# A change to a kernel

A Trainium2 kernel in Tile for eight cores. Each change is traced through the code before it is run; then its result is given, and at the end why.

## The inputs

From the reference program:

~~~python
D_MODEL = 1024
BATCH = 1
SEQ = 256
DEPTH = 2
D_MIX = D_MODEL
CONV_CH = D_MIX // 2
SGU_CH = D_MIX - CONV_CH
CONV_GROUPS = 8
SGU_HEADS = 4
SGU_HEAD_DIM = SGU_CH // SGU_HEADS
CONV_WIDTH = 31
CHUNK = 128
D_IN = 2 * CONV_CH + 2 * SGU_CH
D_FF = 2816
N_EXPERTS = 8
TOP_K = 2
N_DENSE = (DEPTH + 1) // 2
N_MOE = DEPTH // 2
EPS = 1e-6
kernel_name = "hybrid_conv_gmlp_moe_block"
_drawn_inputs = setup_float32
def setup_float32(seed: int = 0) -> dict:
    key = jax.random.key(0)
    ks = jax.random.split(key, 24)
    nrm = lambda k, shp, s: jax.random.normal(k, shp, jnp.float32) * s
    L = DEPTH
    return {
        "x": nrm(ks[0], (BATCH, SEQ, D_MODEL), 1.0),
        "norm_mix": 1.0 + nrm(ks[1], (L, D_MODEL), 0.05),
        "w_in": nrm(ks[2], (L, D_MODEL, D_IN), D_MODEL ** -0.5),
        "conv_w": nrm(ks[3], (L, CONV_WIDTH, 1, CONV_CH), CONV_WIDTH ** -0.5),
        "conv_b": nrm(ks[4], (L, CONV_CH), 0.02),
        "conv_ng": 1.0 + nrm(ks[5], (L, CONV_CH), 0.05),
        "conv_nb": nrm(ks[6], (L, CONV_CH), 0.02),
        "sgu_ng": 1.0 + nrm(ks[7], (L, SGU_CH), 0.05),
        "sgu_nb": nrm(ks[8], (L, SGU_CH), 0.02),
        "sgu_w": nrm(ks[9], (L, SGU_HEADS, CHUNK, CHUNK), CHUNK ** -0.5),
        "sgu_b": 1.0 + nrm(ks[10], (L, SGU_HEADS, CHUNK), 0.1),
        "w_out": nrm(ks[11], (L, D_MIX, D_MODEL), D_MIX ** -0.5),
        "norm_ffn": 1.0 + nrm(ks[12], (L, D_MODEL), 0.05),
        "ffn_wg": nrm(ks[13], (N_DENSE, D_MODEL, D_FF), D_MODEL ** -0.5),
        "ffn_wu": nrm(ks[14], (N_DENSE, D_MODEL, D_FF), D_MODEL ** -0.5),
        "ffn_wd": nrm(ks[15], (N_DENSE, D_FF, D_MODEL), D_FF ** -0.5),
        "moe_router": nrm(ks[16], (N_MOE, D_MODEL, N_EXPERTS), D_MODEL ** -0.5),
        "moe_wg": nrm(ks[17], (N_MOE, N_EXPERTS, D_MODEL, D_FF), D_MODEL ** -0.5),
        "moe_wu": nrm(ks[18], (N_MOE, N_EXPERTS, D_MODEL, D_FF), D_MODEL ** -0.5),
        "moe_wd": nrm(ks[19], (N_MOE, N_EXPERTS, D_FF, D_MODEL), D_FF ** -0.5),
        "norm_final": 1.0 + nrm(ks[20], (D_MODEL,), 0.05),
    }
def setup_float32(seed=0):
    import zlib
    import numpy as np
    out = dict(_drawn_inputs(seed))
    spreads = {}
    factors = {'conv_nb': 3.632, 'sgu_nb': 3.929}
    for name, (base, spread) in spreads.items():
        noise = np.random.default_rng([zlib.crc32(name.encode()), seed]).standard_normal(out[name].shape)
        drawn = base * np.exp(spread * noise) if base else spread * noise
        out[name] = __import__('jax').numpy.asarray(drawn.astype(out[name].dtype))
    for name, factor in factors.items():
        out[name] = (out[name] * factor).astype(out[name].dtype)
    return out
def setup_inputs():
    return {k: jnp.asarray(v).astype(jnp.bfloat16) for k, v in setup_float32(0).items()}
~~~

## The kernel

This version passes the check below. Parts that the changes do not touch are left out, as marked.

~~~python
import numpy as np
import concourse.bass as bass
from concourse import mybir
from concourse.masks import make_identity, make_upper_triangular
BF = mybir.dt.bfloat16
F32 = mybir.dt.float32
I32 = mybir.dt.int32
U32 = mybir.dt.uint32
AF = mybir.ActivationFunctionType
OP = mybir.AluOpType
G = [list(range(8))]
EPS = 1e-6
def input_shard_spec():
    c = ("core_a", "core_b", "hbm")
    p = ("core_a", "core_b")
    return {
        "conv_w": (None, None, None, c),
        "conv_b": (None, c),
        "conv_ng": (None, c),
        "conv_nb": (None, c),
        "sgu_ng": (None, c),
        "sgu_nb": (None, c),
# ... lines 23 to 31 left out
def kernel(tc, ins, outs):
    nc = tc.nc
    E = mybir.EngineType
    with tc.manual_schedule(engines={E.PE, E.Activation, E.DVE, E.SP}):
        _body(tc, ins, outs)
def _body(tc, ins, outs):
    nc = tc.nc
    sy, ac, ve, pe, gp = nc.sync, nc.scalar, nc.vector, nc.tensor, nc.gpsimd
    with tc.sbuf_pool(name="const", bufs=1) as cp, tc.sbuf_pool(name="wk", bufs=1) as wk, \
            tc.sbuf_pool(name="wt", bufs=1) as wt, tc.psum_pool(name="ps", bufs=4) as pp, tc.psum_pool(name="pg", bufs=1) as gpool:
        def ps(dt=F32):
            n = 512 if dt == F32 else 1024
            return pp.tile([128, n], dt, name="b")
        gbk = [gpool.tile([128, 512], F32, name=f"g{j}") for j in range(4)]
        gps = [gbk[j // 2][:, (j % 2) * 256:(j % 2) * 256 + 256] for j in range(8)]
        xin = wk.tile([128, 2, 1024], BF, name="xin", tag="A")
        for c in range(2):
            sy.dma_start(out=xin[:, c, :], in_=ins["x"][0][c * 128:(c + 1) * 128, :])
        pid = sy.partition_id()
        win, wou = [], []
        def gate(d, after):
            tc.add_manual_dep(d.ins, after.ins.name, mybir.DependencyInfo(mybir.DependencyClass.Sync, mybir.DependencyReason.DATA), reason="pace")
        def load_win(l, after=None):
            src = ins["w_in"][l].rearrange("(k p) e -> p k e", p=128)
            w = wt.tile([128, 8, 320], BF, name=f"win{l}", tag="win")
            win.append(w)
            oth = (pid // 2) * 2 + (1 - pid % 2)
            for lo, col in ((128, pid * 64 + 512), (0, pid * 64), (64, pid * 64 + 1024), (192, pid * 64 + 1536), (256, oth * 64 + 1536)):
                d = sy.dma_start(out=w[:, :, lo:lo + 64], in_=src[:, :, bass.ds(col, 64)])
                if after is not None:
                    gate(d, after)
                    after = None
        def load_wou(l, after=None):
            wo = wt.tile([128, 1024], BF, name=f"wou{l}", tag="wou")
            wou.append(wo)
            d = sy.dma_start(out=wo[0:64, :], in_=ins["w_out"][l][bass.ds(pid * 64, 64), :])
            if after is not None:
                gate(d, after)
            sy.dma_start(out=wo[64:128, :], in_=ins["w_out"][l][bass.ds(pid * 64 + 512, 64), :])
        load_win(0)
        pv = wk.tile([64, 128], BF, name="pv", tag="nsq")
        ve.memset(pv[:], 0.0)
        pw = wk.tile([64, 128], BF, name="pw", tag="nh0")
        ve.memset(pw[:], 0.0)
        dmy = cp.tile([128, 8], F32, name="dmy")
        ve.memset(dmy[:], 1.0)
        epst = cp.tile([128, 1], F32, name="epst")
        ve.memset(epst[:], EPS)
        cwv = ins["conv_w"][:].rearrange("l j o c -> l j (o c)")
        pn = wk.tile([16, 128], BF, name="pn", tag="mcs")
        ac.dma_start(out=pn[:], in_=ins["norm_mix"][:].rearrange("l (k p) -> (l k) p", p=128))
        ac.dma_start(out=pv[32:63, 0:64], in_=cwv[0])
        ac.dma_start(out=pv[32:47, 64:128], in_=cwv[0, 16:31])
        ac.dma_start(out=pv[16:18, 0:64], in_=ins["conv_b"][:])
        sgw = wk.tile([128, 2, 128], BF, name="sgw")
        sgb = wk.tile([1, 2, 128], BF, name="sgb")
        snb = wk.tile([128, 2, 64], BF, name="snb")
        xow = [wk.tile([32, 512], BF, name=f"xow{x}", tag=f"pay{x}") for x in range(2)]
        rtr = wk.tile([8, 128, 8], BF, name="rtr", tag="ag1A")
        sy.dma_start(out=sgw[:], in_=ins["sgu_w"][:, 0].rearrange("l t s -> t l s"))
        sy.dma_start(out=sgb[:], in_=ins["sgu_b"][:, 0].rearrange("(o l) t -> o l t", o=1))
        sy.dma_start(out=snb[:], in_=ins["sgu_nb"][:].rearrange("(o l) d -> o l d", o=1).broadcast_to([128, 2, 64]))
        sy.dma_start(out=pw[24:26, 0:64], in_=ins["conv_ng"][:])
        sy.dma_start(out=pw[26:28, 0:64], in_=ins["conv_nb"][:])
        sy.dma_start(out=pw[24:26, 64:128], in_=ins["sgu_ng"][:])
        sy.dma_start(out=pw[32:63, 0:64], in_=cwv[1])
        sy.dma_start(out=pw[32:47, 64:128], in_=cwv[1, 16:31])
        sy.dma_start(out=pw[0:16, :], in_=ins["norm_ffn"][:].rearrange("l (k p) -> (l k) p", p=128))
        sy.dma_start(out=pw[16:24, :], in_=ins["norm_final"][:].rearrange("(k p) -> k p", p=128))
        load_wou(0)
        for x in range(2):
            sy.dma_start(out=xow[x][:], in_=ins["x"][0][bass.ds(pid * 32, 32), x * 512:(x + 1) * 512])
        sy.dma_start(out=rtr[:], in_=ins["moe_router"][0].rearrange("(k p) e -> k p e", p=128))
        wg0 = wt.tile([128, 8, 352], BF, name="wg0", tag="wg0")
        wu0 = wt.tile([128, 8, 352], BF, name="wu0", tag="wu0")
        wd0 = wt.tile([128, 3, 1024], BF, name="wd0", tag="wd0")
        sy.dma_start(out=wg0[:], in_=ins["ffn_wg"][0].rearrange("(k p) f -> p k f", p=128))
        sy.dma_start(out=wu0[:], in_=ins["ffn_wu"][0].rearrange("(k p) f -> p k f", p=128))
        sy.dma_start(out=wd0[:, 0:2, :], in_=ins["ffn_wd"][0][0:256].rearrange("(k p) f -> p k f", p=128))
        sy.dma_start(out=wd0[0:96, 2, :], in_=ins["ffn_wd"][0][256:352])
        mwg, mwu, mwd = [], [], [[], []]
        for e in range(2):
            mwg.append(wt.tile([128, 8, 1408], BF, name=f"mwg{e}"))
            mwu.append(wt.tile([128, 8, 1408], BF, name=f"mwu{e}"))
        for q in range(4):
            mwd[0].append(wt.tile([128, 3, 1024], BF, name=f"mwd0_{q}"))
        idn = cp.tile([128, 128], BF, name="idn")
        make_identity(nc, idn[:])
        one = cp.tile([128, 128], BF, name="one")
        gp.memset(one[:], 1.0)
        idf = cp.tile([128, 128], F32, name="idf")
        make_identity(nc, idf[:])
        onef = cp.tile([128, 128], F32, name="onef")
        gp.memset(onef[:], 1.0)
        cpad = wk.tile([128, 286], BF, name="cpad")
        gp.memset(cpad[:], 0.0)
        cen = cp.tile([128, 64], F32, name="cen")
# ... lines 129 to 132 left out
        o64 = cp.tile([64, 64], BF, name="o64")
        gp.memset(o64[:], 1.0 / 64)
        om = cp.tile([128, 128], BF, name="om")
        gp.memset(om[:], 1.0 / 1024)
        upi = cp.tile([128, 128], BF, name="upi")
        make_upper_triangular(nc, upi[:], 1.0, diag=True)
        ups = cp.tile([128, 128], BF, name="ups")
        make_upper_triangular(nc, ups[:], 1.0, diag=False)
        iot = cp.tile([128, 256], BF, name="iot")
        gp.iota(iot[:], pattern=[[1, 256]], base=0, channel_multiplier=0, allow_small_or_imprecise_dtypes=True)
        io8 = cp.tile([32, 8], F32, name="io8")
        gp.iota(io8[:], pattern=[[1, 8]], base=0, channel_multiplier=0, allow_small_or_imprecise_dtypes=True)
        cnti = cp.tile([1, 4], I32, name="cnti")
        def table(f):
            ac.activation(dmy[:, 0:1], dmy[:, 1:2], f)
        def warm(n, bank=0):
            for _ in range(n):
                pe.matmul(gps[bank].rearrange("p (a b) -> p a b", a=2), lhsT=idn[:],
                          rhs=idn[:].unsqueeze(1).broadcast_to([128, 2, 128]), start=True, stop=True)
# ... lines 152 to 162 left out
        def feed(t, after=None):
            first = True
            while moe_q and t >= moe_q[0][0]:
                cost, dst, src = moe_q.pop(0)
                t -= cost
                if isinstance(dst, tuple):
                    e, q, c = dst
                    if e == 1 and q // 3 >= len(mwd[1]):
                        mwd[1].append(wt.tile([128, 3, 1024], BF, name=f"mwd1_{q // 3}", tag=("wg0", "wu0", "wd0", "mwd1_3")[q // 3]))
                    dst = mwd[e][q // 3][:, q % 3, c[0]:c[1]]
                d = sy.dma_start(out=dst, in_=src)
                if after is not None and first:
                    gate(d, after)
                first = False
        def evac(i, out, in_):
            if i % 2 == 0:
                return ve.tensor_copy(out, in_)
            return ac.copy(out, in_)
        def a2a(send, name):
            tg = {"a": "recv0", "c": "recv1", "e": "recv0", "z": "recv1"}[name]
            recv = [wk.tile([128, 8, 128], BF, name=f"recv{name}{x}", tag=f"{tg}{x}") for x in "AB"]
            with tc.collective(replica_groups=G, shared_outs=[r[:] for r in recv], sems=2, stream=name) as cc:
                inc = [cc.remote_dma_broadcast_einops(recv[x][:], send[x][:], remote_sem=cc.sems[x], rearrange="R p S f -> S p R f") for x in range(2)]
                for x in range(2):
                    cc.wait_inc(cc.sems[x], inc[x], acquire=[recv[x][:]])
            return recv
        def allgather(mine, name, kmajor=False):
            tg = {"b": "ag0", "d": "ag1"}[name]
            al = [wk.tile([128, 8, 128], BF, name=f"ag{name}{x}", tag=f"{tg}{x}") for x in "AB"]
# ... lines 192 to 202 left out
        def residual(xold):
            p = [ps(), ps()]
            for x in range(2):
                pe.matmul(p[x][:, 0:128], lhsT=idf[:], rhs=xold[:, x * 128:(x + 1) * 128], start=True, stop=False)
            return p
        def sum_norm(recv, p, g, name, want):
            sq = wk.tile([128, 256], BF, name="sq" + name, tag="nsq")
            xg = wk.tile([128, 8, 32], F32, name="xg" + name, tag="nxg")
# ... lines 211 to 219 left out
            rs = wk.tile([128, 32], F32, name="rs" + name, tag="nrs")
            ac.activation(rs[:], pm[:, 0:32], AF.Abs_reciprocal_sqrt, bias=epst[:])
            h = [wk.tile([128, 128], want, name=f"h{name}{x}", tag=f"nh{x}") for x in range(2)]
# ... lines 223 to 225 left out
            def save():
                xn = wk.tile([128, 256], F32, name="x" + name, tag="xn" + str(int(name) % 2))
                for x in range(2):
                    ve.tensor_copy(xn[:, x * 128:(x + 1) * 128], p[x][:, 0:128])
                return xn
            return save, h
        last = [None]
        def send_tile(name):
            send = [wk.tile([128, 8, 128], BF, name=f"send{name}{x}", tag=f"send{x}") for x in range(2)]
            return send, [t[:].rearrange("p s (k t) -> p k s t", t=32) for t in send]
        def bank(j, i):
            return gps[2 * j + i]
        def evac_bank(j, sv):
            last[0] = evac(j, sv[j // 2][:, 2 * (j % 2):2 * (j % 2) + 2], gbk[j][:].rearrange("p (i s t) -> p i s t", i=2, t=32))
        def mixer(l, hT, hC, R=None, r0=None):
# ... lines 241 to 243 left out
            def mm_g(k):
                pe.matmul(pg[0:64, 0:256], lhsT=w[:, k, 128:192], rhs=hT(k), start=(k == 0), stop=(k == 7))
            def mm_au(k):
                pe.matmul(pau[:, 0:256], lhsT=w[:, k, 0:128], rhs=hT(k), start=(k == 0), stop=(k == 7))
            def mm_v(k, n):
                pe.matmul(pvs[n][:, 0:128], lhsT=hC(k, n), rhs=w[:, k, 192:320], start=(k == 0), stop=(k == 7))
            th = wk.tile([64, 256], F32, name=f"th{l}", tag="mA")
            vg = wk.tile([128, 2, 128], F32, name=f"vg{l}", tag="mB")
            if R is not None:
# ... lines 253 to 258 left out
                pgR = wk.tile([64, 256], F32, name="pgR", tag="mD")
# ... lines 260 to 263 left out
                consts1(0)
# ... lines 265 to 282 left out
            ug = wk.tile([128, 256], F32, name=f"ug{l}", tag="mC")
            if R is not None:
                th2 = wk.tile([64, 256], F32, name="th2", tag="mD")
# ... lines 286 to 290 left out
            else:
# ... lines 292 to 298 left out
            if R is not None:
                post_conv()
            st = wk.tile([128, 2, 6], F32, name=f"st{l}", tag="mst")
            mv = wk.tile([128, 2, 2], F32, name=f"mv{l}", tag="mmv")
            rv = wk.tile([128, 2], F32, name=f"rv{l}", tag="mrv")
            vh = wk.tile([128, 2, 64], BF, name=f"vh{l}", tag="mvh")
# ... lines 305 to 309 left out
            for n in range(2):
                ve.tensor_scalar(out=vh[:, n, :], in0=vg[:, n, 0:64], scalar1=mv[:, n, 0:1], scalar2=rv[:, n:n + 1], op0=OP.subtract, op1=OP.mult)
            psp = ps()
            yT = wk.tile([128, 256], BF, name=f"yT{l}", tag="myT")
            sq = wk.tile([64, 256], BF, name=f"csq{l}", tag="mcs")
            ac.activation(sq[:], pc[0:64, 0:256], AF.Square, bias=bc[l][:])
# ... lines 316 to 320 left out
            rc = wk.tile([64, 256], F32, name=f"rc{l}", tag="mA")
            ac.activation(rc[:], pvv[0:64, 0:256], AF.Abs_reciprocal_sqrt, bias=epst[0:64, :])
            t2 = wk.tile([128, 2, 128], F32, name=f"t2{l}", tag="mB")
# ... lines 324 to 327 left out
            tt = wk.tile([64, 256], F32, name=f"tt{l}", tag="mD")
# ... lines 329 to 337 left out
        table(AF.Abs_reciprocal_sqrt)
        warm(4)
        ssq = wk.tile([128, 2], F32, name="ssq")
        junk = wk.tile([128, 2, 1024], BF, name="junk", tag="B")
        for c in range(2):
            ac.activation(junk[:, c, :], xin[:, c, :], AF.Square, accum_out=ssq[:, c:c + 1])
        r0 = wk.tile([128, 2], F32, name="r0")
        ac.activation(r0[:], ssq[:], AF.Abs_reciprocal_sqrt, bias=epst[:], scale=1.0 / 1024)
        table(AF.Gelu)
        par = cp.tile([128, 64], F32, name="par")
        par2 = cp.tile([128, 64], F32, name="par2")
        gffn = [par2[:, 0:8], par2[:, 8:16]]
        gfin = par2[:, 16:24]
        hT0 = wk.tile([128, 8, 256], BF, name="hT0", tag="C")
        parn = cp.tile([128, 16], F32, name="parn")
        gmix = [parn[:, 0:8], parn[:, 8:16]]
# ... lines 354 to 356 left out
        for c in range(2):
            p = ps(BF)
            for k in range(8):
                pe.transpose(p[:, k * 128:(k + 1) * 128], xin[:, c, k * 128:(k + 1) * 128], idn[:])
            if c == 0:
                ppv = gps[2].bitcast(BF)
                pe.transpose(ppv[:, 0:64], pv[:], idn[0:64, 0:64])
            ve.tensor_tensor(out=hT0[:, :, c * 128:(c + 1) * 128], in0=p[:].rearrange("p (k t) -> p k t", k=8),
                             in1=gmix[0].unsqueeze(2).broadcast_to([128, 8, 128]), op=OP.mult)
        ve.tensor_copy(par[:], ppv[:, 0:64])
        dg = wk.tile([128, 2, 128], F32, name="dg", tag="nxg")
        for n in range(2):
            ve.tensor_scalar(out=dg[:, n, :], in0=idn[:], scalar1=r0[:, n:n + 1], scalar2=None, op0=OP.mult)
        warm(4)
        cw = [cp.tile([128, 16, 64], BF, name=f"cw{l}") for l in range(2)]
        bc = [cp.tile([64, 1], F32, name=f"bc{l}") for l in range(2)]
        wsT = [cp.tile([128, 128], BF, name=f"wsT{l}") for l in range(2)]
        Bt = [cp.tile([128, 128], F32, name=f"Bt{l}") for l in range(2)]
        def build_cw(l):
            eng = gp
            eng.tensor_tensor(out=cw[l][:], in0=cen[:].unsqueeze(1).broadcast_to([128, 16, 64]),
                              in1=(par, par2)[l][:, 32:48].unsqueeze(2).broadcast_to([128, 16, 64]), op=OP.mult)
        def consts0(l):
            cb = cp.tile([64, 1], BF, name=f"cbb{l}")
            ve.tensor_copy(cb[:], par[0:64, 16 + l:17 + l])
            pb = gps[7]
            pe.matmul(pb[0:64, 0:1], lhsT=o64[:], rhs=cb[:], start=True, stop=True)
            ve.tensor_tensor(out=bc[l][:], in0=par[0:64, 16 + l:17 + l], in1=pb[0:64, 0:1], op=OP.subtract)
        def consts1(l):
            pt = gps[2].bitcast(BF)
            pe.transpose(pt[:, 0:128], sgw[:, l, :], idn[:])
            ve.tensor_tensor(out=wsT[l][:], in0=pt[:, 0:128], in1=upi[:], op=OP.mult)
        def consts2(l):
            pB = gps[3]
            pe.matmul(pB[64:128, 0:128], lhsT=snb[:, l, :], rhs=wsT[l][:], start=True, stop=False)
            pe.matmul(pB[64:128, 0:128], lhsT=one[0:1, 0:64], rhs=sgb[0:1, l, :], start=False, stop=True)
            ve.tensor_copy(Bt[l][64:128, :], pB[64:128, 0:128])
        consts0(0)
        build_cw(0)
        Rb = wk.tile([128, 256], F32, name="Rb", tag="xn1")
        def bcast_r():
            pR = gps[4]
            for n in range(2):
                pe.matmul(pR[:, n * 128:(n + 1) * 128], lhsT=onef[:], rhs=dg[:, n, :], start=True, stop=True)
            return pR
        def post_conv():
            consts2(0)
            ppw = gps[6].bitcast(BF)
            pe.transpose(ppw[:, 0:64], pw[:], idn[0:64, 0:64])
            ve.tensor_copy(par2[:], ppw[:, 0:64])
# ... lines 407 to 412 left out
        xT = wk.tile([128, 256], F32, name="xT0", tag="xn0")
        ve.tensor_copy(xT[:], pxo[:, 0:256])
        rtf = cp.tile([128, 8, 8], F32, name="rtf")
# ... lines 416 to 430 left out
        consts1(1)
        consts2(1)
        warm(12)
        act = wk.tile([128, 3, 256], BF, name="act0")
        kk = [128, 128, 96]
        def gu(f, pq, k0, k1):
            m = kk[f]
            for u, wsrc in enumerate((wg0, wu0)):
                for k in range(k0, k1):
                    pe.matmul(pq[u][0:m, 0:256], lhsT=wsrc[:, k, f * 128:f * 128 + m], rhs=a1[k // 4][:, k % 4], start=(k == 0), stop=(k == 7))
        def glu(f, pq):
            m = kk[f]
            sg = wk.tile([128, 256], F32, name=f"sg{f}", tag=f"sgm{f}")
            ac.activation(sg[0:m, :], pq[0][0:m, 0:256], AF.Silu)
            ve.tensor_tensor(out=act[0:m, f, :], in0=sg[0:m, :], in1=pq[1][0:m, 0:256], op=OP.mult)
# ... lines 446 to 454 left out
        send, sv = send_tile("f")
        def down(j, i, q):
            k = 2 * j + i
            pe.matmul(bank(j, i), lhsT=wd0[0:kk[q], q, k * 128:(k + 1) * 128], rhs=act[0:kk[q], q, :], start=(q == 0), stop=(q == 2))
# ... lines 459 to 487 left out
        h3b = wk.tile([128, 256], BF, name="h3b")
# ... lines 489 to 493 left out
        pth = ps(BF)
        for k in range(8):
            pe.transpose(pth[0:32, k * 128:(k + 1) * 128], h3b[:, k * 32:(k + 1) * 32], idn[:])
        pay = [wk.tile([32, 512], BF, name=f"pay{x}", tag=f"pay{x}") for x in range(2)]
        lg = wk.tile([32, 8], F32, name="lg")
        ve.tensor_copy(lg[:], pl[0:32, 0:8])
        m8 = wk.tile([32, 8], F32, name="m8")
        ve.max(m8[:], lg[:])
        dl = wk.tile([32, 4], F32, name="dl")
        ve.tensor_tensor(out=dl[:, 0:1], in0=m8[:, 1:2], in1=m8[:, 0:1], op=OP.subtract)
        ac.activation(dl[:, 1:2], dl[:, 0:1], AF.Tanh, scale=0.5)
        ac.copy(pay[0][:], pth[0:32, 0:512])
        ac.copy(pay[1][:], pth[0:32, 512:1024])
        i8 = wk.tile([32, 8], U32, name="i8")
        ve.max_index(i8[:], m8[:], lg[:])
        ve.tensor_copy(dl[:, 2:4], i8[:, 0:2])
        oh = wk.tile([32, 4, 8], F32, name="oh")
        for q in range(2):
            ve.tensor_scalar(out=oh[:, q, :], in0=io8[:], scalar1=dl[:, 2 + q:3 + q], scalar2=0.5, op0=OP.is_equal, op1=OP.mult)
        ve.tensor_tensor(out=oh[:, 2, :], in0=oh[:, 0, :], in1=oh[:, 1, :], op=OP.add)
        ve.tensor_tensor(out=oh[:, 3, :], in0=oh[:, 1, :], in1=oh[:, 0, :], op=OP.subtract)
        gd = wk.tile([32, 8], BF, name="gd")
        ig = ve.scalar_tensor_tensor(out=gd[:], in0=oh[:, 3, :], scalar=dl[:, 1:2], in1=oh[:, 2, :], op0=OP.mult, op1=OP.add)
        x3 = sv3()
        hall = [wk.tile([128, 2, 512], BF, name=f"hall{x}", tag=f"ag1{x}") for x in "AB"]
        gall = wk.tile([128, 2, 8], BF, name="gall")
# ... lines 520 to 527 left out
        warm(20)
        vpid = ve.partition_id()
        gt = wk.tile([128, 2, 2], F32, name="gt")
        ve.tensor_copy(gt[:], gall[:, :, bass.ds((vpid // 2) * 2, 2)])
        mb = wk.tile([128, 2, 2], BF, name="mb")
        ve.tensor_scalar(out=mb[:], in0=gt[:], scalar1=0.0, scalar2=None, op0=OP.is_gt)
        mf = wk.tile([128, 2, 2], F32, name="mf")
        ve.tensor_scalar(out=mf[:], in0=gt[:], scalar1=0.0, scalar2=None, op0=OP.is_gt)
        pk = ps()
# ... lines 537 to 542 left out
        po = wk.tile([128, 6], F32, name="po")
        ve.tensor_copy(po[:], pk[:, 0:6])
        cnt = wk.tile([1, 4], I32, name="cnt")
        ve.tensor_scalar(out=cnt[0:1, 0:2], in0=po[0:1, 4:6], scalar1=64.0, scalar2=None, op0=OP.max)
        P = wk.tile([128, 2, 2, 256], BF, name="P", tag="send0")
        PG = wk.tile([128, 2, 2, 256], BF, name="PG", tag="send1")
        for e in range(2):
            for c in range(2):
                ve.tensor_scalar(out=P[:, c, e, :], in0=iot[:], scalar1=po[:, 2 * c + e:2 * c + e + 1], scalar2=mf[:, c, e:e + 1], op0=OP.is_equal, op1=OP.mult)
        n2 = wk.tile([1, 2], F32, name="n2")
        ve.tensor_scalar(out=n2[:], in0=po[0:1, 4:6], scalar1=128.5, scalar2=255.0, op0=OP.is_gt, op1=OP.mult)
        ve.tensor_scalar(out=cnt[0:1, 2:4], in0=n2[:], scalar1=1.0, scalar2=None, op0=OP.add)
        nE = {}
        def load_n(e):
            for eng in (pe, ac, ve):
                rg = eng.value_load(cnt[0:1, e:e + 1], min_val=64, max_val=256)
                eng.move_shape([eng.shape_register(e)], [[(1, rg)]])
                nE[(eng, e)] = eng.shape_register(e)
        def load_b2():
            for e in range(2):
                rg = pe.value_load(cnt[0:1, 2 + e:3 + e], min_val=1, max_val=256)
                pe.move_shape([pe.shape_register(4 + e)], [[(1, rg)]])
                nE[("b2", e)] = pe.shape_register(4 + e)
        load_n(0)
        hse = [wk.tile([128, 8, 256], BF, name="hs0", tag="A"), wk.tile([128, 8, 256], BF, name="hs1", tag="B")]
        sgt = []
        for i in range(3):
            t = wk.tile([128, 256], F32, name=f"sgm{i}", tag=f"sgm{i}")
            gp.memset(t[:], 0.0)
            sgt.append(t)
        ys = [[wk.tile([128, 1024], BF, name=f"ys{e}{x}", tag=("ag0", "recv0")[e] + x) for x in "AB"] for e in range(2)]
        def dyn_copy(i, e, out, in_):
            if i % 2 == 0:
                ve.tensor_copy(out.shape_from_register(nE[(ve, e)]), in_.shape_from_register(nE[(ve, e)]))
            else:
                ac.activation(out.shape_from_register(nE[(ac, e)]), in_.shape_from_register(nE[(ac, e)]), AF.Copy)
        def gather(e):
            r = nE[(pe, e)]
            for j in range(4):
                p = ps()
                for i in range(2):
                    k = 2 * j + i
                    for c in range(2):
                        pe.matmul(p[:, i * 256:(i + 1) * 256].shape_from_register(r), lhsT=hall[k // 4][:, c, (k % 4) * 128:(k % 4) * 128 + 128],
                                  rhs=P[:, c, e, :].shape_from_register(r), start=(c == 0), stop=(c == 1))
                for i in range(2):
                    dyn_copy(i, e, hse[e][:, 2 * j + i, :], p[:, i * 256:(i + 1) * 256])
        aTs = [wk.tile([128, 11, 256], BF, name=f"aT{e}", tag="C" if e == 0 else "Cx") for e in range(1)]
        def gate_up(e, f, aT):
            r = nE[(pe, e)]
            p = [gps[2 * (f % 4)], gps[2 * (f % 4) + 1]]
            for u, wsrc in enumerate((mwg[e], mwu[e])):
                for k in range(8):
                    pe.matmul(p[u].shape_from_register(r), lhsT=wsrc[:, k, f * 128:(f + 1) * 128],
                              rhs=hse[e][:, k, :].shape_from_register(r), start=(k == 0), stop=(k == 7))
            sg = sgt[f % 3]
            ac.activation(sg[:].shape_from_register(nE[(ac, e)]), p[0].shape_from_register(nE[(ac, e)]), AF.Silu)
            ve.tensor_tensor(out=aT[:, f, :], in0=sg[:], in1=p[1], op=OP.mult)
        Gm = wk.tile([128, 2, 2, 256], BF, name="Gm")
        def build_pg():
            for e in range(2):
                for c in range(2):
                    ve.tensor_scalar(out=PG[:, c, e, :], in0=P[:, c, e, :], scalar1=gt[:, c, e:e + 1], scalar2=None, op0=OP.mult)
        def build_g():
            for e in range(2):
                p = ps(BF)
                for b in range(2):
                    for c in range(2):
                        pe.transpose(p[:, b * 256 + c * 128:b * 256 + c * 128 + 128], PG[:, c, e, b * 128:(b + 1) * 128], idn[:])
                for b in range(2):
                    evac(b, Gm[:, e, b, :].rearrange("p (q c) -> p c q", c=2), p[:, b * 256:(b + 1) * 256].rearrange("p (c q) -> p c q", c=2))
        def down_e(e, aT):
            r = nE[(pe, e)]
            yd = wk.tile([128, 8, 256], BF, name=f"yd{e}", tag="A" if e == 0 else "B")
            for j in range(4):
                for i in range(2):
                    k = 2 * j + i
                    for f in range(11):
                        pe.matmul(bank(j, i).shape_from_register(r), lhsT=mwd[e][f // 3][:, f % 3, k * 128:(k + 1) * 128],
                                  rhs=aT[:, f, :].shape_from_register(r), start=(f == 0), stop=(f == 10))
                evac(j, yd[:, 2 * j:2 * j + 2, :], gbk[j][:].rearrange("p (i t) -> p i t", i=2))
            return yd
        def slotmajor(e, b, yd):
            p = ps(BF)
            for k in range(8):
                pe.transpose(p[:, k * 128:(k + 1) * 128], yd[:, k, b * 128:(b + 1) * 128], idn[:])
            ve.tensor_copy(ys[e][b][:, 0:512], p[:, 0:512])
            ac.copy(ys[e][b][:, 512:1024], p[:, 512:1024])
        def comb(e, b, j, i, first, last):
            k = 2 * j + i
            o, q = bank(j, i), Gm[:, e, b, :]
            if b == 1:
                o = o.shape_from_register(nE[("b2", e)])
                q = q.shape_from_register(nE[("b2", e)])
            pe.matmul(o, lhsT=ys[e][b][:, k * 128:(k + 1) * 128], rhs=q, start=first, stop=last)
        gather(0)
        aT = aTs[0]
# ... lines 640 to 647 left out
        yd0 = down_e(0, aT)
        aT = wk.tile([128, 11, 256], BF, name="aT1", tag="C")
        for f in range(11):
            gate_up(1, f, aT)
            if f == 1:
                slotmajor(0, 0, yd0)
            if f == 3:
                slotmajor(0, 1, yd0)
        yd1 = down_e(1, aT)
        load_b2()
        send, sv = send_tile("z")
        for j in range(4):
            comb(0, 0, j, 0, True, False)
            comb(0, 1, j, 0, False, False)
        slotmajor(1, 0, yd1)
        slotmajor(1, 1, yd1)
        for j in range(4):
            comb(1, 0, j, 0, False, False)
            comb(1, 1, j, 0, False, True)
            comb(0, 0, j, 1, True, False)
            comb(0, 1, j, 1, False, False)
            comb(1, 0, j, 1, False, False)
            comb(1, 1, j, 1, False, True)
            evac_bank(j, sv)
# ... lines 672 to 676 left out
        fin = [wk.tile([32, 512], BF, name=f"fin{x}", tag=f"pay{x}") for x in range(2)]
        fall = [wk.tile([128, 2, 512], BF, name=f"fall{x}", tag=f"ag0{x}") for x in "AB"]
# ... lines 679 to 690 left out
~~~

## The check

Each version is built for the chip and then run in the instruction-level simulator with its race detector on. The run must end, and the outputs must be finite and agree with the reference within bounds. A version can fail by a data race, a semaphore race, a deadlock, NaN or inf, wrong values, a read of memory that it has not written, or a refusal by the build. The simulator fills memory that was never written with NaN and refuses most reads of bytes that still belong to an earlier tile. Tile gives a tile its slot at its first write; tiles of one tag take their slots in the order in which the code first writes them, while other ready work may be reordered; a deadlock over slots is found when the kernel is built. The race detector takes semaphore waits and drains, with what follows from them, as order. Queue order serves between TensorE's matmuls and transposes, except in the row-tile case below; on another engine it does not order a compute instruction's write after an earlier compute instruction's read, whatever the distance. It also counts as data races, when nothing orders them, two engines on one PSUM bank and 32-partition quadrant, reads included; two matmuls from different row tiles of one tiling mode into one bank and quadrant; and two Pool instructions in which different Q7 cores both read or both write the same 16 partitions, the cores being counted from each operand's start partition. A wait on an engine's compute instruction covers its earlier compute instructions. Most reads of SBUF or PSUM bytes last written under another tensor's name are refused, padding included.

## Change 1, to the kernel above

~~~diff
--- before.py
+++ after.py
@@ -48,6 +48,8 @@
         for c in range(2):
             sy.dma_start(out=xin[:, c, :], in_=ins["x"][0][c * 128:(c + 1) * 128, :])
         pid = sy.partition_id()
+        vpid = ve.partition_id()
+        voff = (vpid % 2) * 64
         win, wou = [], []
         def gate(d, after):
             tc.add_manual_dep(d.ins, after.ins.name, mybir.DependencyInfo(mybir.DependencyClass.Sync, mybir.DependencyReason.DATA), reason="pace")
@@ -55,9 +57,8 @@
             src = ins["w_in"][l].rearrange("(k p) e -> p k e", p=128)
             w = wt.tile([128, 8, 320], BF, name=f"win{l}", tag="win")
             win.append(w)
-            oth = (pid // 2) * 2 + (1 - pid % 2)
-            for lo, col in ((128, pid * 64 + 512), (0, pid * 64), (64, pid * 64 + 1024), (192, pid * 64 + 1536), (256, oth * 64 + 1536)):
-                d = sy.dma_start(out=w[:, :, lo:lo + 64], in_=src[:, :, bass.ds(col, 64)])
+            for lo, col, m in ((128, pid * 64 + 512, 64), (0, pid * 64, 64), (64, pid * 64 + 1024, 64), (192, (pid // 2) * 128 + 1536, 128)):
+                d = sy.dma_start(out=w[:, :, lo:lo + m], in_=src[:, :, bass.ds(col, m)])
                 if after is not None:
                     gate(d, after)
                     after = None
@@ -80,6 +81,7 @@
         cwv = ins["conv_w"][:].rearrange("l j o c -> l j (o c)")
         pn = wk.tile([16, 128], BF, name="pn", tag="mcs")
         ac.dma_start(out=pn[:], in_=ins["norm_mix"][:].rearrange("l (k p) -> (l k) p", p=128))
+        ac.activation(dmy[:, 0:1], dmy[:, 1:2], AF.Abs_reciprocal_sqrt)
         ac.dma_start(out=pv[32:63, 0:64], in_=cwv[0])
         ac.dma_start(out=pv[32:47, 64:128], in_=cwv[0, 16:31])
         ac.dma_start(out=pv[16:18, 0:64], in_=ins["conv_b"][:])
@@ -88,25 +90,27 @@
         snb = wk.tile([128, 2, 64], BF, name="snb")
         xow = [wk.tile([32, 512], BF, name=f"xow{x}", tag=f"pay{x}") for x in range(2)]
         rtr = wk.tile([8, 128, 8], BF, name="rtr", tag="ag1A")
+        wg0 = wt.tile([128, 8, 352], BF, name="wg0", tag="wg0")
+        wu0 = wt.tile([128, 8, 352], BF, name="wu0", tag="wu0")
+        wd0 = wt.tile([128, 3, 1024], BF, name="wd0", tag="wd0")
         sy.dma_start(out=sgw[:], in_=ins["sgu_w"][:, 0].rearrange("l t s -> t l s"))
         sy.dma_start(out=sgb[:], in_=ins["sgu_b"][:, 0].rearrange("(o l) t -> o l t", o=1))
         sy.dma_start(out=snb[:], in_=ins["sgu_nb"][:].rearrange("(o l) d -> o l d", o=1).broadcast_to([128, 2, 64]))
+        load_wou(0)
+        sy.dma_start(out=wg0[:, 0:4], in_=ins["ffn_wg"][0][0:512].rearrange("(k p) f -> p k f", p=128))
         sy.dma_start(out=pw[24:26, 0:64], in_=ins["conv_ng"][:])
         sy.dma_start(out=pw[26:28, 0:64], in_=ins["conv_nb"][:])
+        sy.dma_start(out=wg0[:, 4:8], in_=ins["ffn_wg"][0][512:1024].rearrange("(k p) f -> p k f", p=128))
         sy.dma_start(out=pw[24:26, 64:128], in_=ins["sgu_ng"][:])
         sy.dma_start(out=pw[32:63, 0:64], in_=cwv[1])
+        sy.dma_start(out=wu0[:, 0:4], in_=ins["ffn_wu"][0][0:512].rearrange("(k p) f -> p k f", p=128))
         sy.dma_start(out=pw[32:47, 64:128], in_=cwv[1, 16:31])
         sy.dma_start(out=pw[0:16, :], in_=ins["norm_ffn"][:].rearrange("l (k p) -> (l k) p", p=128))
         sy.dma_start(out=pw[16:24, :], in_=ins["norm_final"][:].rearrange("(k p) -> k p", p=128))
-        load_wou(0)
+        sy.dma_start(out=wu0[:, 4:8], in_=ins["ffn_wu"][0][512:1024].rearrange("(k p) f -> p k f", p=128))
         for x in range(2):
             sy.dma_start(out=xow[x][:], in_=ins["x"][0][bass.ds(pid * 32, 32), x * 512:(x + 1) * 512])
         sy.dma_start(out=rtr[:], in_=ins["moe_router"][0].rearrange("(k p) e -> k p e", p=128))
-        wg0 = wt.tile([128, 8, 352], BF, name="wg0", tag="wg0")
-        wu0 = wt.tile([128, 8, 352], BF, name="wu0", tag="wu0")
-        wd0 = wt.tile([128, 3, 1024], BF, name="wd0", tag="wd0")
-        sy.dma_start(out=wg0[:], in_=ins["ffn_wg"][0].rearrange("(k p) f -> p k f", p=128))
-        sy.dma_start(out=wu0[:], in_=ins["ffn_wu"][0].rearrange("(k p) f -> p k f", p=128))
         sy.dma_start(out=wd0[:, 0:2, :], in_=ins["ffn_wd"][0][0:256].rearrange("(k p) f -> p k f", p=128))
         sy.dma_start(out=wd0[0:96, 2, :], in_=ins["ffn_wd"][0][256:352])
         mwg, mwu, mwd = [], [], [[], []]
@@ -261,7 +265,7 @@
                 ac.activation(th[:], pgR[:], AF.Tanh, scale=0.5)
                 for k in range(8):
                     mm_au(k)
-                consts1(0)
+                wst0 = consts1(0)
                 for n in range(2):
                     for k in range(8):
                         mm_v(k, n)
@@ -288,6 +292,7 @@
                 ve.tensor_tensor(out=cpad[64:128, 14:270], in0=th2[:], in1=pau[0:64, 0:256], op=OP.mult)
                 ve.tensor_tensor(out=ug[64:128, :], in0=pau[64:128, 0:256], in1=Rb[64:128, :], op=OP.mult)
                 ac.activation(ug[64:128, :], ug[64:128, :], AF.Gelu)
+                wst0()
             else:
                 ve.scalar_tensor_tensor(out=cpad[0:64, 30:286], in0=th[:], scalar=1.0, in1=pau[0:64, 0:256], op0=OP.add, op1=OP.mult)
                 ve.scalar_tensor_tensor(out=cpad[64:128, 14:270], in0=th[:], scalar=1.0, in1=pau[0:64, 0:256], op0=OP.add, op1=OP.mult)
@@ -296,8 +301,6 @@
             pc = ps()
             for j in range(16):
                 pe.matmul(pc[0:64, 0:256], lhsT=cw[l][:, j, :], rhs=cpad[:, j:j + 256], start=(j == 0), stop=(j == 15))
-            if R is not None:
-                post_conv()
             st = wk.tile([128, 2, 6], F32, name=f"st{l}", tag="mst")
             mv = wk.tile([128, 2, 2], F32, name=f"mv{l}", tag="mmv")
             rv = wk.tile([128, 2], F32, name=f"rv{l}", tag="mrv")
@@ -307,12 +310,16 @@
             for n in range(2):
                 ve.bn_aggr(mv[:, n, :], st[:, n, :])
             ac.activation(rv[:], mv[:, :, 1], AF.Abs_reciprocal_sqrt, bias=epst[:])
+            if R is not None:
+                consts0(0)
+            sq = wk.tile([64, 256], BF, name=f"csq{l}", tag="mcs")
+            ac.activation(sq[:], pc[0:64, 0:256], AF.Square, bias=bc[l][:])
             for n in range(2):
-                ve.tensor_scalar(out=vh[:, n, :], in0=vg[:, n, 0:64], scalar1=mv[:, n, 0:1], scalar2=rv[:, n:n + 1], op0=OP.subtract, op1=OP.mult)
+                ve.tensor_scalar(out=vh[:, n, :], in0=vg[:, n, bass.ds(voff, 64)], scalar1=mv[:, n, 0:1], scalar2=rv[:, n:n + 1], op0=OP.subtract, op1=OP.mult)
+            if R is not None:
+                post_conv()
             psp = ps()
             yT = wk.tile([128, 256], BF, name=f"yT{l}", tag="myT")
-            sq = wk.tile([64, 256], BF, name=f"csq{l}", tag="mcs")
-            ac.activation(sq[:], pc[0:64, 0:256], AF.Square, bias=bc[l][:])
             pvv = ps()
             pe.matmul(pvv[0:64, 0:256], lhsT=o64[:], rhs=sq[:], start=True, stop=True)
             for n in range(2):
@@ -335,7 +342,6 @@
                 evac_bank(j, sv)
             table(AF.Abs_reciprocal_sqrt)
             return send
-        table(AF.Abs_reciprocal_sqrt)
         warm(4)
         ssq = wk.tile([128, 2], F32, name="ssq")
         junk = wk.tile([128, 2, 1024], BF, name="junk", tag="B")
@@ -355,18 +361,19 @@
         pe.transpose(ppn[:, 0:16], pn[:], idn[0:16, 0:16])
         ve.tensor_copy(parn[:], ppn[:, 0:16])
         for c in range(2):
-            p = ps(BF)
-            for k in range(8):
-                pe.transpose(p[:, k * 128:(k + 1) * 128], xin[:, c, k * 128:(k + 1) * 128], idn[:])
-            if c == 0:
-                ppv = gps[2].bitcast(BF)
-                pe.transpose(ppv[:, 0:64], pv[:], idn[0:64, 0:64])
-            ve.tensor_tensor(out=hT0[:, :, c * 128:(c + 1) * 128], in0=p[:].rearrange("p (k t) -> p k t", k=8),
-                             in1=gmix[0].unsqueeze(2).broadcast_to([128, 8, 128]), op=OP.mult)
-        ve.tensor_copy(par[:], ppv[:, 0:64])
+            for x in range(2):
+                p = ps(BF)
+                for k in range(4):
+                    pe.transpose(p[:, k * 128:(k + 1) * 128], xin[:, c, (4 * x + k) * 128:(4 * x + k + 1) * 128], idn[:])
+                if c == 0 and x == 1:
+                    ppv = gps[2].bitcast(BF)
+                    pe.transpose(ppv[:, 0:64], pv[:], idn[0:64, 0:64])
+                ve.tensor_tensor(out=hT0[:, 4 * x:4 * x + 4, c * 128:(c + 1) * 128], in0=p[:, 0:512].rearrange("p (k t) -> p k t", k=4),
+                                 in1=gmix[0][:, 4 * x:4 * x + 4].unsqueeze(2).broadcast_to([128, 4, 128]), op=OP.mult)
         dg = wk.tile([128, 2, 128], F32, name="dg", tag="nxg")
         for n in range(2):
             ve.tensor_scalar(out=dg[:, n, :], in0=idn[:], scalar1=r0[:, n:n + 1], scalar2=None, op0=OP.mult)
+        ve.tensor_copy(par[:], ppv[:, 0:64])
         warm(4)
         cw = [cp.tile([128, 16, 64], BF, name=f"cw{l}") for l in range(2)]
         bc = [cp.tile([64, 1], F32, name=f"bc{l}") for l in range(2)]
@@ -376,22 +383,23 @@
             eng = gp
             eng.tensor_tensor(out=cw[l][:], in0=cen[:].unsqueeze(1).broadcast_to([128, 16, 64]),
                               in1=(par, par2)[l][:, 32:48].unsqueeze(2).broadcast_to([128, 16, 64]), op=OP.mult)
+        cbs = [cp.tile([64, 1], BF, name=f"cbb{l}") for l in range(2)]
+        for l in range(2):
+            ve.tensor_copy(cbs[l][:], par[0:64, 16 + l:17 + l])
         def consts0(l):
-            cb = cp.tile([64, 1], BF, name=f"cbb{l}")
-            ve.tensor_copy(cb[:], par[0:64, 16 + l:17 + l])
+            cb = cbs[l]
             pb = gps[7]
             pe.matmul(pb[0:64, 0:1], lhsT=o64[:], rhs=cb[:], start=True, stop=True)
             ve.tensor_tensor(out=bc[l][:], in0=par[0:64, 16 + l:17 + l], in1=pb[0:64, 0:1], op=OP.subtract)
         def consts1(l):
             pt = gps[2].bitcast(BF)
             pe.transpose(pt[:, 0:128], sgw[:, l, :], idn[:])
-            ve.tensor_tensor(out=wsT[l][:], in0=pt[:, 0:128], in1=upi[:], op=OP.mult)
+            return lambda: ve.tensor_tensor(out=wsT[l][:], in0=pt[:, 0:128], in1=upi[:], op=OP.mult)
         def consts2(l):
             pB = gps[3]
             pe.matmul(pB[64:128, 0:128], lhsT=snb[:, l, :], rhs=wsT[l][:], start=True, stop=False)
             pe.matmul(pB[64:128, 0:128], lhsT=one[0:1, 0:64], rhs=sgb[0:1, l, :], start=False, stop=True)
             ve.tensor_copy(Bt[l][64:128, :], pB[64:128, 0:128])
-        consts0(0)
         build_cw(0)
         Rb = wk.tile([128, 256], F32, name="Rb", tag="xn1")
         def bcast_r():
@@ -428,7 +436,7 @@
         load_wou(1, last[0])
         feed(9.5)
         consts0(1)
-        consts1(1)
+        consts1(1)()
         consts2(1)
         warm(12)
         act = wk.tile([128, 3, 256], BF, name="act0")
@@ -501,19 +509,19 @@
         ve.max(m8[:], lg[:])
         dl = wk.tile([32, 4], F32, name="dl")
         ve.tensor_tensor(out=dl[:, 0:1], in0=m8[:, 1:2], in1=m8[:, 0:1], op=OP.subtract)
+        ac.copy(pay[0][:], pth[0:32, 0:512])
         ac.activation(dl[:, 1:2], dl[:, 0:1], AF.Tanh, scale=0.5)
-        ac.copy(pay[0][:], pth[0:32, 0:512])
         ac.copy(pay[1][:], pth[0:32, 512:1024])
         i8 = wk.tile([32, 8], U32, name="i8")
         ve.max_index(i8[:], m8[:], lg[:])
-        ve.tensor_copy(dl[:, 2:4], i8[:, 0:2])
-        oh = wk.tile([32, 4, 8], F32, name="oh")
+        oh = wk.tile([32, 2, 8], F32, name="oh")
+        ve.tensor_tensor(out=oh[:], in0=io8[:].unsqueeze(1).broadcast_to([32, 2, 8]), in1=i8[:, 0:2].unsqueeze(2).broadcast_to([32, 2, 8]), op=OP.is_equal)
         for q in range(2):
-            ve.tensor_scalar(out=oh[:, q, :], in0=io8[:], scalar1=dl[:, 2 + q:3 + q], scalar2=0.5, op0=OP.is_equal, op1=OP.mult)
-        ve.tensor_tensor(out=oh[:, 2, :], in0=oh[:, 0, :], in1=oh[:, 1, :], op=OP.add)
-        ve.tensor_tensor(out=oh[:, 3, :], in0=oh[:, 1, :], in1=oh[:, 0, :], op=OP.subtract)
+            ve.tensor_scalar(out=dl[:, 2 + q:3 + q], in0=dl[:, 1:2], scalar1=(-0.5, 0.5)[q], scalar2=0.5, op0=OP.mult, op1=OP.add)
+        gd0 = wk.tile([32, 8], F32, name="gd0")
+        ve.tensor_scalar(out=gd0[:], in0=oh[:, 0, :], scalar1=dl[:, 2:3], scalar2=None, op0=OP.mult)
         gd = wk.tile([32, 8], BF, name="gd")
-        ig = ve.scalar_tensor_tensor(out=gd[:], in0=oh[:, 3, :], scalar=dl[:, 1:2], in1=oh[:, 2, :], op0=OP.mult, op1=OP.add)
+        ig = ve.scalar_tensor_tensor(out=gd[:], in0=oh[:, 1, :], scalar=dl[:, 3:4], in1=gd0[:], op0=OP.mult, op1=OP.add)
         x3 = sv3()
         hall = [wk.tile([128, 2, 512], BF, name=f"hall{x}", tag=f"ag1{x}") for x in "AB"]
         gall = wk.tile([128, 2, 8], BF, name="gall")
@@ -525,14 +533,14 @@
             for x, t in enumerate((hall[0], gall, hall[1])):
                 cc.wait_inc(cc.sems[x], inc[x], acquire=[t[:]])
         feed(100, ig)
-        warm(20)
-        vpid = ve.partition_id()
+        warm(10)
+        gsl = gall[:, :, bass.ds((vpid // 2) * 2, 2)]
+        mb = wk.tile([128, 2, 2], BF, name="mb")
+        ve.tensor_scalar(out=mb[:], in0=gsl, scalar1=0.0, scalar2=None, op0=OP.is_gt)
+        mf = wk.tile([128, 2, 2], F32, name="mf")
+        ve.tensor_scalar(out=mf[:], in0=gsl, scalar1=0.0, scalar2=None, op0=OP.is_gt)
         gt = wk.tile([128, 2, 2], F32, name="gt")
-        ve.tensor_copy(gt[:], gall[:, :, bass.ds((vpid // 2) * 2, 2)])
-        mb = wk.tile([128, 2, 2], BF, name="mb")
-        ve.tensor_scalar(out=mb[:], in0=gt[:], scalar1=0.0, scalar2=None, op0=OP.is_gt)
-        mf = wk.tile([128, 2, 2], F32, name="mf")
-        ve.tensor_scalar(out=mf[:], in0=gt[:], scalar1=0.0, scalar2=None, op0=OP.is_gt)
+        ve.tensor_copy(gt[:], gsl)
         pk = ps()
         pe.matmul(pk[:, 4:6], lhsT=one[:], rhs=mb[:, 0, :], start=True, stop=False)
         pe.matmul(pk[:, 4:6], lhsT=one[:], rhs=mb[:, 1, :], start=False, stop=True)
@@ -540,18 +548,12 @@
         pe.matmul(pk[:, 2:4], lhsT=ups[:], rhs=mb[:, 1, :], start=True, stop=False)
         pe.matmul(pk[:, 2:4], lhsT=one[:], rhs=mb[:, 0, :], start=False, stop=True)
         warm(5)
+        cnt = wk.tile([1, 4], I32, name="cnt")
+        ve.tensor_scalar(out=cnt[0:1, 0:2], in0=pk[0:1, 4:6], scalar1=64.0, scalar2=None, op0=OP.max)
         po = wk.tile([128, 6], F32, name="po")
         ve.tensor_copy(po[:], pk[:, 0:6])
-        cnt = wk.tile([1, 4], I32, name="cnt")
-        ve.tensor_scalar(out=cnt[0:1, 0:2], in0=po[0:1, 4:6], scalar1=64.0, scalar2=None, op0=OP.max)
         P = wk.tile([128, 2, 2, 256], BF, name="P", tag="send0")
         PG = wk.tile([128, 2, 2, 256], BF, name="PG", tag="send1")
-        for e in range(2):
-            for c in range(2):
-                ve.tensor_scalar(out=P[:, c, e, :], in0=iot[:], scalar1=po[:, 2 * c + e:2 * c + e + 1], scalar2=mf[:, c, e:e + 1], op0=OP.is_equal, op1=OP.mult)
-        n2 = wk.tile([1, 2], F32, name="n2")
-        ve.tensor_scalar(out=n2[:], in0=po[0:1, 4:6], scalar1=128.5, scalar2=255.0, op0=OP.is_gt, op1=OP.mult)
-        ve.tensor_scalar(out=cnt[0:1, 2:4], in0=n2[:], scalar1=1.0, scalar2=None, op0=OP.add)
         nE = {}
         def load_n(e):
             for eng in (pe, ac, ve):
@@ -560,9 +562,14 @@
                 nE[(eng, e)] = eng.shape_register(e)
         def load_b2():
             for e in range(2):
-                rg = pe.value_load(cnt[0:1, 2 + e:3 + e], min_val=1, max_val=256)
-                pe.move_shape([pe.shape_register(4 + e)], [[(1, rg)]])
-                nE[("b2", e)] = pe.shape_register(4 + e)
+                for eng in (pe, ac):
+                    rg = eng.value_load(cnt[0:1, 2 + e:3 + e], min_val=1, max_val=256)
+                    eng.move_shape([eng.shape_register(4 + e)], [[(1, rg)]])
+                    nE[(eng, "b2", e)] = eng.shape_register(4 + e)
+        def build_p(e):
+            for c in range(2):
+                ve.tensor_scalar(out=P[:, c, e, :], in0=iot[:], scalar1=po[:, 2 * c + e:2 * c + e + 1], scalar2=mf[:, c, e:e + 1], op0=OP.is_equal, op1=OP.mult)
+        build_p(0)
         load_n(0)
         hse = [wk.tile([128, 8, 256], BF, name="hs0", tag="A"), wk.tile([128, 8, 256], BF, name="hs1", tag="B")]
         sgt = []
@@ -571,6 +578,8 @@
             gp.memset(t[:], 0.0)
             sgt.append(t)
         ys = [[wk.tile([128, 1024], BF, name=f"ys{e}{x}", tag=("ag0", "recv0")[e] + x) for x in "AB"] for e in range(2)]
+        for e in range(2):
+            gp.memset(ys[e][1][:], 0.0)
         def dyn_copy(i, e, out, in_):
             if i % 2 == 0:
                 ve.tensor_copy(out.shape_from_register(nE[(ve, e)]), in_.shape_from_register(nE[(ve, e)]))
@@ -611,31 +620,41 @@
                         pe.transpose(p[:, b * 256 + c * 128:b * 256 + c * 128 + 128], PG[:, c, e, b * 128:(b + 1) * 128], idn[:])
                 for b in range(2):
                     evac(b, Gm[:, e, b, :].rearrange("p (q c) -> p c q", c=2), p[:, b * 256:(b + 1) * 256].rearrange("p (c q) -> p c q", c=2))
-        def down_e(e, aT):
+        def down_j(e, aT, yd, j):
             r = nE[(pe, e)]
-            yd = wk.tile([128, 8, 256], BF, name=f"yd{e}", tag="A" if e == 0 else "B")
-            for j in range(4):
+            for i in range(2):
+                k = 2 * j + i
+                for f in range(11):
+                    pe.matmul(bank(j, i).shape_from_register(r), lhsT=mwd[e][f // 3][:, f % 3, k * 128:(k + 1) * 128],
+                              rhs=aT[:, f, :].shape_from_register(r), start=(f == 0), stop=(f == 10))
+            evac(j, yd[:, 2 * j:2 * j + 2, :], gbk[j][:].rearrange("p (i t) -> p i t", i=2))
+        def slotmajor(e, j, yd):
+            for b in range(2):
+                p = ps(BF)
                 for i in range(2):
-                    k = 2 * j + i
-                    for f in range(11):
-                        pe.matmul(bank(j, i).shape_from_register(r), lhsT=mwd[e][f // 3][:, f % 3, k * 128:(k + 1) * 128],
-                                  rhs=aT[:, f, :].shape_from_register(r), start=(f == 0), stop=(f == 10))
-                evac(j, yd[:, 2 * j:2 * j + 2, :], gbk[j][:].rearrange("p (i t) -> p i t", i=2))
-            return yd
-        def slotmajor(e, b, yd):
-            p = ps(BF)
-            for k in range(8):
-                pe.transpose(p[:, k * 128:(k + 1) * 128], yd[:, k, b * 128:(b + 1) * 128], idn[:])
-            ve.tensor_copy(ys[e][b][:, 0:512], p[:, 0:512])
-            ac.copy(ys[e][b][:, 512:1024], p[:, 512:1024])
-        def comb(e, b, j, i, first, last):
-            k = 2 * j + i
-            o, q = bank(j, i), Gm[:, e, b, :]
+                    pe.transpose(p[:, i * 128:(i + 1) * 128], yd[:, 2 * j + i, b * 128:(b + 1) * 128], idn[:])
+                o, q = ys[e][b][:, j * 256:(j + 1) * 256], p[:, 0:256]
+                if b == 0:
+                    ve.tensor_copy(o, q)
+                else:
+                    r = nE[(ac, "b2", e)]
+                    ac.activation(o.shape_from_register(r), q.shape_from_register(r), AF.Copy)
+        def comb(e, b, o, k, first, last):
+            q = Gm[:, e, b, :]
             if b == 1:
-                o = o.shape_from_register(nE[("b2", e)])
-                q = q.shape_from_register(nE[("b2", e)])
+                o = o.shape_from_register(nE[(pe, "b2", e)])
+                q = q.shape_from_register(nE[(pe, "b2", e)])
             pe.matmul(o, lhsT=ys[e][b][:, k * 128:(k + 1) * 128], rhs=q, start=first, stop=last)
+        def comb_k(o, k):
+            comb(0, 0, o, k, True, False)
+            comb(0, 1, o, k, False, False)
+            comb(1, 0, o, k, False, False)
+            comb(1, 1, o, k, False, True)
         gather(0)
+        build_p(1)
+        n2 = wk.tile([1, 2], F32, name="n2")
+        ve.tensor_scalar(out=n2[:], in0=po[0:1, 4:6], scalar1=128.5, scalar2=255.0, op0=OP.is_gt, op1=OP.mult)
+        ve.tensor_scalar(out=cnt[0:1, 2:4], in0=n2[:], scalar1=1.0, scalar2=None, op0=OP.add)
         aT = aTs[0]
         for f in range(11):
             gate_up(0, f, aT)
@@ -645,30 +664,36 @@
                 build_g()
         load_n(1)
         gather(1)
-        yd0 = down_e(0, aT)
+        yd0 = wk.tile([128, 8, 256], BF, name="yd0", tag="A")
+        for j in range(4):
+            down_j(0, aT, yd0, j)
+        load_b2()
         aT = wk.tile([128, 11, 256], BF, name="aT1", tag="C")
         for f in range(11):
             gate_up(1, f, aT)
-            if f == 1:
-                slotmajor(0, 0, yd0)
-            if f == 3:
-                slotmajor(0, 1, yd0)
-        yd1 = down_e(1, aT)
-        load_b2()
+            if 1 <= f <= 4:
+                slotmajor(0, f - 1, yd0)
         send, sv = send_tile("z")
-        for j in range(4):
-            comb(0, 0, j, 0, True, False)
-            comb(0, 1, j, 0, False, False)
+        yd1 = wk.tile([128, 8, 256], BF, name="yd1", tag="B")
+        def comb_j(j):
+            for i in range(2):
+                comb_k(bank(j, i), 2 * j + i)
+            if j < 3:
+                evac_bank(j, sv)
+        down_j(1, aT, yd1, 0)
+        down_j(1, aT, yd1, 1)
         slotmajor(1, 0, yd1)
+        down_j(1, aT, yd1, 2)
         slotmajor(1, 1, yd1)
-        for j in range(4):
-            comb(1, 0, j, 0, False, False)
-            comb(1, 1, j, 0, False, True)
-            comb(0, 0, j, 1, True, False)
-            comb(0, 1, j, 1, False, False)
-            comb(1, 0, j, 1, False, False)
-            comb(1, 1, j, 1, False, True)
-            evac_bank(j, sv)
+        comb_j(0)
+        down_j(1, aT, yd1, 3)
+        slotmajor(1, 2, yd1)
+        comb_j(1)
+        comb_j(2)
+        slotmajor(1, 3, yd1)
+        for i in range(2):
+            comb_k(gbk[3 * (1 - i)][:, 0:256], 6 + i)
+            evac(i, sv[1][:, 2 + i], gbk[3 * (1 - i)][:, 0:256].rearrange("p (s t) -> p s t", t=32))
         table(AF.Abs_reciprocal_sqrt)
         recv = a2a(send, "z")
         pr = residual(x3)
~~~

### Trace

1. Hunks in order.
 - `vpid`, `voff` are taken early on the Vector queue.
 - `load_win`: columns 192:320 become one 128-wide copy.
 - The `Abs_reciprocal_sqrt` table touch moves among the Scalar DMAs.
 - `wg0`/`wu0` loads are split in halves; `load_wou(0)` moves earlier.
 - `consts1` returns its Vector half as a closure, called as `wst0()` after the Gelu.
 - `consts0(0)`, `sq` and `post_conv` move around `vh`; `vh` reads `vg` at `voff`.
 - hT0 is built in four tiles of 512 columns; the `par` copy follows `dg`; `cbs` is made ahead.
 - Router gate: `oh` has two planes, plus `gd0`.
 - `gsl` feeds `mb`, `mf`, `gt`; `cnt` is read from `pk`; `P` is built per expert.
 - `load_b2` also loads Scalar registers; `ys[e][1]` is zeroed on Pool.
 - `down_j`, `slotmajor`, `comb_k` are interleaved; the last two blocks use banks 3 and 0.

2. w_in columns. For pid 5 the old pieces were `pid*64+1536` = 1856 at 192 and the partner's 1792 at 256. The new copy starts at (5//2)*128+1536 = 1792, 128 wide, so pid 5's own half sits at 64 in `vg`. `voff = (vpid % 2) * 64` = 64, which matches. For pid 4, voff is 0. The last pid ends at 1920+128 = 2048 = D_IN. Statistics over all 128 do not depend on order. The lines that fill `vg` are left out; the visible `mm_v` still uses `w[:, k, 192:320]`.

3. Split loads. 0:512 fills k 0..3 and 512:1024 fills 4..7 of both tiles; nothing is left unwritten. `dmy` is set by `ve.memset` before the early activation reads it.

4. hT0. x=0 covers k 0..3, x=1 covers 4..7; `p[:, 0:512]` is exactly the four transposes, so no unwritten half is read. `ppv` in gps[2] (bank 1) is read by the `par` copy after `dg`; the visible `warm(4)` calls write bank 0. `cbs` reads columns 16 and 17 of `par` after that copy, and `build_cw(0)` follows it too.

5. Does the delayed `wst0()` lose `pt`? `pt` is gps[2], bank 1. Between them the printed PE work is `mm_v` into `pvs`, whose allocation is left out; no printed line writes gps[2] there. The next printed bank 1 user, `consts2(0)`, sits in `post_conv` after `wst0()`, and its `wsT[0]` is written by then.

6. Does the moved `consts0(0)` starve `sq` or form a cycle? Scalar: `rv`, then `sq`. Vector: `bn_aggr`, then the `bc[0]` subtraction, then `vh`. PE: conv, then the 64-row matmul into gps[7]. `sq` needs `bc[0]`, which needs only that matmul and `par`; `vh` needs `rv`. No back edge. In bank 3, `ppw` then lands in gps[6] with K=64 from partition 0, the same row tile as `o64`, so queue order serves, and Tile serializes the Vector read of that bank. `Bt[0]` and `par2` are still written before the code after `psp`; the readers there are left out.

7. Router. dl[1] = t = tanh((m1-m0)/2). Old: 0.5(oh0+oh1)+0.5t(oh1-oh0). New: dl[2] = 0.5-0.5t multiplies oh0, and dl[3] = 0.5+0.5t multiplies oh1. Equal. `i8` is U32 against fp32 `io8`; the Trainium skill says the Vector engine converts integer operands, exact below 2^24, and indices are 0..7. The step-0 broadcasts are inputs only. Closed by `scalar=dl[:, 3:4], in1=gd0[:]`.

8. Counts. `pk[0:1, 4:6]` is one PSUM input and its group has ended; later groups in the bank clear only bits. `cnt[0:1, 0:2]` precedes `load_n(0)`. `cnt[0:1, 2:4]` is written after gather(0), before `load_b2()`, which stands after expert 0's down. gather(0) needs `P[:, :, 0]`, from `build_p(0)`; gather(1) and `build_pg` come after `build_p(1)`.

9. `slotmajor` with b=1 and a count of 128 or less: r=1, so the Scalar engine writes column 0 of each 256-column block. The comb reads 128-column weights from `ys[e][1]`. Who wrote the others? `gp.memset(ys[e][1][:], 0.0)`, under the same name, whole tile. The Scalar write overlaps the memset and so waits for it, and PE waits for Scalar. With more than 128, r=256 and the block is full. `Gm[:, e, 1, :]` is zero when no slot lies there, so the one-column product adds zero. The slots belong to tags ag0B and recv0B, whose earlier tiles were consumed in earlier phases; `fall` comes later on ag0.

10. Registers `(ac, "b2", e)` exist before the first `slotmajor(0, 0, yd0)` at f=1 of expert 1, since `load_b2()` precedes that loop. f=1..4 gives j=0..3, filling 1024 columns. Each `p[:, 0:256]` is written by two transposes.

11. Comb order. comb_j(0) needs blocks 0,1: slotmajor(1,0) is done. comb_j(1) needs 2,3: slotmajor(1,1). comb_j(2) needs 4,5: slotmajor(1,2). The last two need 6,7: slotmajor(1,3). So no read precedes its write.

12. Banks and accumulation bits. In a bank, old code held one half open at a time; `comb_k` runs all four matmuls of one half before the next half's start=True. That clears bits of a finished group, not data. comb_j(0) writes bank 0 after down_j(1,0) evacuated it; down_j(1,3) uses bank 3. Final i=0: gbk[3], k=6; i=1: gbk[0], k=7, after `evac_bank(0)` read it. The two evacuations, Vector on bank 3 and Scalar on bank 0, do not collide.

13. Destination of the last blocks: `sv[1][:, 2 + i]` is k = 4+2+i = 6+i, shape [128, 8, 32], matching the rearranged source. j=0..2 cover k 0..5. The send tiles use P's and PG's slots, whose last readers, gather(1) and `build_g`, run before. yd1 on tag B follows the last gate_up(1) read of hs1. Columns past n in `yd` are old finite PSUM values multiplied by zero rows of Gm.

14. `last[0]` is now the j=2 evacuation for z; whether the left-out tail uses it cannot be told, and it would be pacing.

15. Forecast: no fault found. The riskiest new access is the comb's read of the partly copied `ys[e][1]`, closed by the Pool memset. The residual doubt is the left-out mixer allocations between `consts1(0)` and `wst0()`. A pass is expected.

Verdict before the run: it passes the check (chance of passing: 83 in 100).

### Result

The version passed the check.

## Why change 1 passed

A near version read memory that it had not written, or went out of bounds:

~~~text
concourse.bass_interp.WorkerFailure: Worker process crashed during simulation: 1 (exit code 1), 2 (exit code 1), 3 (exit code 1), 4 (exit code 1), 5 (exit code 1), 6 (exit code 1), 7 (exit code 1), 8 (exit code 1)
Worker 1 raised RuntimeError: Attempt to read data for sbuf tensor ys0B_1145 (id: 160) accessed memory that's potentially conflicting with
- agbB_514 (line 195, id: 90)
(The other workers' errors are in this exception's `raised`, and on stderr.)
~~~

From that version to this one:

~~~diff
--- before.py
+++ after.py
@@ -579,4 +579,6 @@
             sgt.append(t)
         ys = [[wk.tile([128, 1024], BF, name=f"ys{e}{x}", tag=("ag0", "recv0")[e] + x) for x in "AB"] for e in range(2)]
+        for e in range(2):
+            gp.memset(ys[e][1][:], 0.0)
         def dyn_copy(i, e, out, in_):
             if i % 2 == 0:
~~~

The riskiest place is the second slot block. `slotmajor` now copies b=1 with `ac.activation(o.shape_from_register(r), q.shape_from_register(r), AF.Copy)`. The count `r` comes from `n2`: 0·1+1 = 1 column when an expert has at most 128 tokens, 255+1 = 256 otherwise. With r = 1, only column 0 of each 256-column block of `ys[e][1]` is written, yet `comb` still reads `lhsT=ys[e][b][:, k * 128:(k + 1) * 128]`, all 128 columns. The added `gp.memset(ys[e][1][:], 0.0)` writes the whole tile under its own name first. The partial copy then lands on zeros, and the product with `Gm[:, e, 1, :]` stays finite.

The near version differs only by lacking that memset. Its message names a read of `ys0B` conflicting with `agbB`. `ys[0][1]` has tag `ag0B`, the slot that `allgather("b")` used for `agbB`, so the columns left by the short copy still belonged to the earlier tile. The reader was likely a `comb(0, 1, ...)` matmul; the message does not name the instruction. The deciding rule, a refused read of another tile's bytes, comes from the message and the check. `ys[1][1]`, on `recv0B`, has the same exposure and the same cover; the message names only `ys0B`.

On a chip. No chip run of this version is shown, and a pass in the simulator leaves that open.

The trace in hindsight. Step 9 decided it: it found the one-column copy, the 128-column read and the memset that covers the rest.

Step 12's "In a bank, old code held one half open at a time" holds: the old loop opened i=0 in all four banks, and in each bank it closed that half before it opened i=1.

Step 5 rested on left-out mixer lines for what lies between `consts1(0)` and `wst0()`, step 2 on the lines filling `vg`, and step 6 on the readers of `Bt[0]`. The pass settles these doubts for the simulator only. Step 14's doubt about `last[0]` as pacing caused no failure.

To carry over. When a full-tile copy becomes a register-shaped one, compare the shortest count with what later matmuls read at fixed width, and find the full-tile write under the same name that covers the difference.
